# Rescheduling of output stores against input loads: later and regrouped stores, one block's store split in two, and new waits on the load queue and GpSimd

A Trainium2 kernel in Tile, reviewed for correctness before it was run.

## The reference

~~~python
import numpy as np
def setup_inputs():
    batch, seq_len, in_dim, out_dim = 16, 2048, 256, 256
    rank = 16
    return {
        "x": np.random.randn(batch, seq_len, in_dim).astype(np.float32),
        "W": np.random.randn(in_dim, out_dim).astype(np.float32) * 0.02,
        "lora_A": np.random.randn(in_dim, rank).astype(np.float32) * 0.02,
        "lora_B": np.random.randn(rank, out_dim).astype(np.float32) * 0.02,
        "m": np.abs(np.random.randn(out_dim).astype(np.float32)) + 0.1,
        "scale": np.float32(1.0),
    }
def reference(x: np.ndarray, W: np.ndarray, lora_A: np.ndarray, lora_B: np.ndarray,
              m: np.ndarray, scale: float) -> np.ndarray:
    batch, seq_len, in_dim = x.shape
    out_dim = W.shape[1]
    W_adapted = W + scale * (lora_A @ lora_B)
    W_norm = np.sqrt(np.sum(W_adapted ** 2, axis=0, keepdims=True) + 1e-8)
    W_normalized = W_adapted / W_norm
    W_final = W_normalized * m
    x_flat = x.reshape(-1, in_dim)
    y = x_flat @ W_final
    return y.reshape(batch, seq_len, out_dim).astype(np.float32)
import numpy as _np_drawn
_drawn = setup_inputs
def setup_inputs():
    _np_drawn.random.seed(185791344)
    return _drawn()
~~~

## The kernel before

This version passed the check below.

~~~python
from contextlib import ExitStack
import concourse.bass as bass
import concourse.tile as tile
from concourse import bass_utils, mybir
from concourse.masks import make_identity
from concourse._compat import with_exitstack
@with_exitstack
def kernel_body(
    ctx: ExitStack,
    tc: tile.TileContext,
    x: bass.AP,
    W: bass.AP,
    lora_A: bass.AP,
    lora_B: bass.AP,
    m: bass.AP,
    scale: float,
    out: bass.AP,
):
    nc = tc.nc
    P = 128
    FP32 = mybir.dt.float32
    BF16 = mybir.dt.bfloat16
    AF = mybir.ActivationFunctionType
    ALU = mybir.AluOpType
    x_flat = x.flatten_outer_dims()
    out_flat = out.flatten_outer_dims()
    N, IN = x_flat.shape
    OUT = W.shape[1]
    R = lora_A.shape[1]
    KC = IN // P
    J = 4
    DJ = 32
    BLK = DJ * P
    NBLK = N // BLK
    assert IN == OUT and IN % P == 0 and OUT % P == 0 and N % BLK == 0
    XBUFS = 5
    CH = DJ // J
    NCH = NBLK * CH
    NPR = NCH // 2
    PRB = CH // 2
    NXB = 2
    HOLD = 13
    NXT = 2
    F8 = 2 * J * P
    PE = mybir.EngineType.PE
    critical = ExitStack()
    critical.enter_context(tc.tile_critical())
    def sb(name, shape, dtype):
        return ctx.enter_context(nc.sbuf_tensor(name, shape, dtype))
    def ps(name, shape, dtype):
        return ctx.enter_context(nc.psum_tensor(name, shape, dtype))
    x_bufs = [sb(f"x_sb{k}", [P, DJ, IN], FP32) for k in range(XBUFS)]
    xb_bufs = [sb(f"xb{k}", [P, 2 * J, IN], BF16) for k in range(NXB)]
    xt_bufs = [sb(f"xt{k}", [P, F8, KC], BF16) for k in range(NXT)]
    w_nat = sb("w_nat", [P, KC, OUT], FP32)
    a_nat = sb("a_nat", [P, KC, R], FP32)
    b_nat = sb("b_nat", [R, OUT], FP32)
    m_row = sb("m_row", [1, OUT], FP32)
    identity = sb("identity", [P, P], FP32)
    zeros = sb("zeros", [P, P], FP32)
    ones = sb("ones", [P, P], FP32)
    eps_col = sb("eps_col", [P, 1], FP32)
    warm = sb("warm", [P, 1], FP32)
    b_bf = sb("b_bf", [R, OUT], BF16)
    aT = sb("aT", [R, KC * P], BF16)
    wa = sb("wa", [P, KC, OUT], FP32)
    sq = sb("sq", [P, KC, OUT], FP32)
    wam = sb("wam", [P, KC, OUT], FP32)
    norm = sb("norm", [P, OUT], FP32)
    rnorm = sb("rnorm", [P, OUT], FP32)
    m_all = sb("m_all", [P, OUT], FP32)
    w_final = sb("w_final", [P, KC, OUT], BF16)
    xt_ps = [ps(f"xt_ps{k}", [P, F8], FP32) for k in range(2)]
    y_ps = [ps(f"y_ps{k}", [P, J, OUT], FP32) for k in range(2)]
    aT_ps = y_ps[0][0:R, 0, :]
    ab_ps = y_ps[0][:, 2:4, :]
    n2_ps = y_ps[1][:, 0, :]
    mb_ps = y_ps[1][:, 2, :]
    late = [nc.alloc_semaphore(f"store{b}") for b in range(NBLK - XBUFS, NBLK + 1)]
    sems = {f"store{NBLK - XBUFS + k}": s for k, s in enumerate(late)}
    def sem(name):
        if name not in sems:
            sems[name] = tc.alloc_semaphore(name)
        return sems[name]
    loads = [(0, 2), (2, CH - 2)] + [(b * CH, CH) for b in range(1, NBLK - 1)]
    loads += [(NCH - CH, CH // 2), (NCH - CH // 2, CH // 2)]
    load_of = {g: n for n, (g0, cnt) in enumerate(loads) for g in range(g0, g0 + cnt)}
    stores = [(b * CH, CH) for b in range(NBLK - 1)]
    stores += [(NCH - CH, CH // 2), (NCH - CH // 2, CH // 2)]
    issue = [max(g0 + cnt - 1, HOLD + n) for n, (g0, cnt) in enumerate(stores)]
    def in_sbuf(g0, cnt):
        b, c = divmod(g0, CH)
        return x_bufs[b % XBUFS][:, c * J : (c + cnt) * J, :]
    def in_dram(dram, g0, cnt):
        if g0 + cnt <= CH:
            block = dram[0:BLK].rearrange("(p j) k -> p j k", p=P)
            return block[:, g0 * J : (g0 + cnt) * J, :]
        return dram[g0 * J * P : (g0 + cnt) * J * P].rearrange("(p j) k -> p j k", p=P)
    def load_x(n):
        nc.sync.dma_start(
            out=in_sbuf(*loads[n]), in_=in_dram(x_flat, *loads[n])
        ).then_inc(sem(f"load{n}"), 16)
    def store_y(n):
        nc.scalar.dma_start(
            out=in_dram(out_flat, *stores[n]), in_=in_sbuf(*stores[n])
        ).then_inc(sem(f"store{n}"), 16)
    nc.sync.dma_start(
        out=w_nat[:], in_=W.rearrange("(p t) o -> p t o", t=KC)
    ).then_inc(sem("load_w"), 16)
    nc.scalar.dma_start(
        out=a_nat[:], in_=lora_A.rearrange("(p t) r -> p t r", t=KC)
    ).then_inc(sem("load_a"), 16)
    nc.scalar.dma_start(out=b_nat[:], in_=lora_B).then_inc(sem("load_b"), 16)
    nc.scalar.dma_start(out=m_row[:], in_=m[None, :]).then_inc(sem("load_m"), 16)
    for n in range(len(loads)):
        b = loads[n][0] // CH
        if b >= XBUFS and loads[n][0] % CH == 0:
            nc.sync.wait_ge(sem(f"store{b - XBUFS}"), 16)
        load_x(n)
    nc.gpsimd.memset(zeros[:], 0.0).then_inc(sem("pool"), 1)
    nc.gpsimd.wait_ge(sem("pool"), 1)
    nc.gpsimd.affine_select(
        out=identity[:],
        in_=zeros[:],
        compare_op=ALU.not_equal,
        fill=1.0,
        base=0,
        pattern=[[-1, P]],
        channel_multiplier=1,
    ).then_inc(sem("ident"), 1)
    for p in range(NPR):
        b, c = divmod(p, PRB)
        if p == 0 or load_of[2 * p - 1] != load_of[2 * p]:
            nc.gpsimd.wait_ge(sem(f"load{load_of[2 * p]}"), 16)
        if p == 0:
            nc.gpsimd.wait_ge(sem("dve"), 4)
        if p >= NXB:
            nc.gpsimd.wait_ge(sem("turned"), p - NXB + 1)
        nc.gpsimd.tensor_copy(
            out=xb_bufs[p % NXB][:],
            in_=x_bufs[b % XBUFS][:, 2 * c * J : 2 * (c + 1) * J, :],
        ).then_inc(sem("rounded"), 1)
    nc.gpsimd.wait_ge(sem("turned"), NPR - NXB + 1)
    nc.gpsimd.memset(xb_bufs[NPR % NXB][:], 0.0).then_inc(sem("rounded"), 1)
    dv = sem("dve")
    nc.vector.memset(ones[:], 1.0)
    nc.vector.memset(eps_col[:], 1e-8).then_inc(dv, 1)
    nc.vector.wait_ge(sem("load_b"), 16)
    nc.vector.tensor_copy(out=b_bf[:], in_=b_nat[:])
    nc.vector.wait_ge(sem("pe"), 1)
    nc.vector.tensor_copy(out=aT[:], in_=aT_ps).then_inc(dv, 1)
    nc.vector.wait_ge(sem("load_w"), 16)
    nc.vector.wait_ge(sem("pe"), 2)
    nc.vector.scalar_tensor_tensor(
        out=wa[:], in0=ab_ps, scalar=float(scale), in1=w_nat[:], op0=ALU.mult, op1=ALU.add
    ).then_inc(dv, 1)
    nc.vector.wait_ge(dv, 3)
    nc.vector.tensor_mul(out=sq[:], in0=wa[:], in1=wa[:]).then_inc(dv, 1)
    nc.vector.wait_ge(sem("pe"), 4)
    nc.vector.tensor_copy(out=m_all[:], in_=mb_ps).then_inc(dv, 1)
    nc.vector.wait_ge(dv, 5)
    for t in range(KC):
        i = nc.vector.tensor_mul(out=wam[:, t], in0=wa[:, t], in1=m_all[:])
    i.then_inc(dv, 1)
    nc.vector.wait_ge(sem("act"), 1)
    nc.vector.reciprocal(out=rnorm[:], in_=norm[:]).then_inc(dv, 1)
    nc.vector.wait_ge(dv, 7)
    for t in range(KC):
        i = nc.vector.tensor_mul(out=w_final[:, t], in0=wam[:, t], in1=rnorm[:])
    i.then_inc(dv, 1)
    for p in range(NPR):
        nc.vector.wait_ge(sem("turned"), p + 1)
        nc.vector.tensor_copy(
            out=xt_bufs[p % NXT][:].rearrange("p r t -> p (r t)").bitcast(FP32),
            in_=xt_ps[p % 2][:],
        ).then_inc(sem("copied"), 1)
    nc.scalar.wait_ge(dv, 1)
    nc.scalar.activation(out=warm[:], in_=eps_col[:], func=AF.Sqrt)
    nc.scalar.wait_ge(sem("pe"), 3)
    nc.scalar.activation(
        out=norm[:], in_=n2_ps, func=AF.Sqrt, bias=eps_col[:]
    ).then_inc(sem("act"), 1)
    for g in range(NCH):
        b, c = divmod(g, CH)
        nc.scalar.wait_ge(sem("product"), g + 1)
        nc.scalar.copy(
            out=x_bufs[b % XBUFS][:, c * J : (c + 1) * J, :], in_=y_ps[g % 2][:]
        ).then_inc(sem("room"), 1)
        for n in range(len(stores)):
            if issue[n] == g:
                nc.scalar.drain().then_inc(sem("done"), 1)
                nc.scalar.wait_ge(sem("done"), n + 1)
                store_y(n)
    pe = sem("pe")
    nc.tensor.wait_ge(sem("ident"), 1)
    nc.tensor.wait_ge(sem("load_a"), 16)
    for t in range(KC):
        i = nc.tensor.transpose(aT_ps[:, t * P : (t + 1) * P], a_nat[:, t, :], identity[:])
    i.then_inc(pe, 1)
    nc.tensor.wait_ge(dv, 2)
    for t in range(KC):
        i = nc.tensor.matmul(
            ab_ps[:, t, :], aT[:, t * P : (t + 1) * P], b_bf[:], start=True, stop=True
        )
    i.then_inc(pe, 1)
    nc.tensor.wait_ge(dv, 4)
    for t in range(KC):
        i = nc.tensor.matmul(
            n2_ps, ones[:], sq[:, t, :], start=(t == 0), stop=(t == KC - 1)
        )
    i.then_inc(pe, 1)
    nc.tensor.wait_ge(sem("load_m"), 16)
    nc.tensor.matmul(mb_ps, ones[0:1, :], m_row[:], start=True, stop=True).then_inc(pe, 1)
    def take(name):
        nc.tensor.sem_inc(sem(name), -1).wait_op(sem(name), 1, "sem-ge")
    j_order = []
    for a in range(J // 2):
        j_order.append(a)
        j_order.append(a + J // 2)
    def turned(p):
        take("rounded")
        for j in range(2 * J):
            i = nc.tensor.transpose(
                xt_ps[p % 2][:, j * P : (j + 1) * P],
                xb_bufs[p % NXB][:, j, :].bitcast(FP32),
                identity[:],
            )
        i.then_inc(sem("turned"), 1)
    def product(p):
        take("copied")
        for h in range(2):
            take("room")
            for t in range(KC):
                for j in j_order:
                    r = (h * J + j) * P
                    i = nc.tensor.matmul(
                        y_ps[h][:, j, :],
                        xt_bufs[p % NXT][:, r : r + P, t],
                        w_final[:, t, :],
                        start=(t == 0 and (j % (J // 2)) == 0),
                        stop=(t == KC - 1 and (j % (J // 2)) == (J // 2) - 1),
                    )
            i.then_inc(sem("product"), 1)
    turned(0)
    nc.tensor.wait_ge(dv, 8)
    nc.tensor.sem_inc(sem("room"), 2)
    with nc.Fori(0, NPR // 2, 1, engines=[PE], head_slot={PE: 128}):
        turned(1)
        product(0)
        turned(0)
        product(1)
    critical.close()
    tc.close()
    tc.compile()
    for s in late:
        nc.sync.wait_ge(s, 16)
        nc.sync.sem_clear(s)
_INS = ['x', 'W', 'lora_A', 'lora_B', 'm', 'scale']
_OUTS = [((16, 2048, 256), 'float32')]
_NUMBERS = {'scale': 1.0}
def kernel(**inputs):
    import numpy as _np
    import concourse.bacc as _bacc
    import concourse.tile as _tile
    from concourse import mybir as _mybir
    from concourse.bass_utils import run_bass_kernel_spmd as _run
    nc = _bacc.Bacc("TRN2", target_bir_lowering=False, num_devices=1)
    arrays, args = {}, []
    for name in _INS:
        if name in _NUMBERS:
            args.append(_NUMBERS[name])
            continue
        a = _np.ascontiguousarray(inputs[name])
        if a.dtype.kind in "iu":
            a = a.astype(_np.int64)
        arrays[f"in_{name}_dram"] = a
        args.append(nc.dram_tensor(f"in_{name}_dram", a.shape, _mybir.dt.from_np(a.dtype), kind="ExternalInput").ap())
    for i, (shape, dtype) in enumerate(_OUTS):
        dt = _mybir.dt.from_np(_np.dtype(dtype))
        args.append(nc.dram_tensor(f"out_{i}_dram", shape, dt, kind="ExternalOutput").ap())
    with _tile.TileContext(nc) as tc:
        kernel_body(tc, *args)
    r = _run(nc, [arrays], core_ids=[0])
    got = tuple(r.results[0][f"out_{i}_dram"] for i in range(len(_OUTS)))
    return got[0]
~~~

## The change

The change separates DMA reads and writes in time. The first three block stores are held until late in the input stream, the loads that reuse their buffers wait for all three together, and GpSimd pauses at pair 14 until the third store has landed. Block 3's store is split into a part of three chunks sent early and a part of five chunks sent with the remaining stores from chunk 52 on. One more late semaphore is allocated for the extra store, and a few satisfied waits are added at the end of the GpSimd stream.

~~~diff
--- before.py
+++ after.py
@@ -38,9 +38,12 @@
     NCH = NBLK * CH
     NPR = NCH // 2
     PRB = CH // 2
     NXB = 2
-    HOLD = 13
+    HOLD = 22
+    REST = 14
+    LATE = 52
+    IDLE = 8
     NXT = 2
     F8 = 2 * J * P
     PE = mybir.EngineType.PE
     critical = ExitStack()
@@ -75,20 +78,26 @@
     aT_ps = y_ps[0][0:R, 0, :]
     ab_ps = y_ps[0][:, 2:4, :]
     n2_ps = y_ps[1][:, 0, :]
     mb_ps = y_ps[1][:, 2, :]
-    late = [nc.alloc_semaphore(f"store{b}") for b in range(NBLK - XBUFS, NBLK + 1)]
+    late = [nc.alloc_semaphore(f"store{b}") for b in range(NBLK - XBUFS, NBLK + 2)]
     sems = {f"store{NBLK - XBUFS + k}": s for k, s in enumerate(late)}
     def sem(name):
         if name not in sems:
             sems[name] = tc.alloc_semaphore(name)
         return sems[name]
     loads = [(0, 2), (2, CH - 2)] + [(b * CH, CH) for b in range(1, NBLK - 1)]
     loads += [(NCH - CH, CH // 2), (NCH - CH // 2, CH // 2)]
     load_of = {g: n for n, (g0, cnt) in enumerate(loads) for g in range(g0, g0 + cnt)}
-    stores = [(b * CH, CH) for b in range(NBLK - 1)]
+    FULL = NBLK - XBUFS
+    stores = [(b * CH, CH) for b in range(FULL)]
+    stores += [(FULL * CH, 3), (FULL * CH + 3, CH - 3)]
+    stores += [(b * CH, CH) for b in range(FULL + 1, NBLK - 1)]
     stores += [(NCH - CH, CH // 2), (NCH - CH // 2, CH // 2)]
-    issue = [max(g0 + cnt - 1, HOLD + n) for n, (g0, cnt) in enumerate(stores)]
+    issue = [
+        max(g0 + cnt - 1, HOLD + n if n <= FULL else LATE + n - FULL - 1)
+        for n, (g0, cnt) in enumerate(stores)
+    ]
     def in_sbuf(g0, cnt):
         b, c = divmod(g0, CH)
         return x_bufs[b % XBUFS][:, c * J : (c + cnt) * J, :]
     def in_dram(dram, g0, cnt):
@@ -113,10 +122,11 @@
     nc.scalar.dma_start(out=b_nat[:], in_=lora_B).then_inc(sem("load_b"), 16)
     nc.scalar.dma_start(out=m_row[:], in_=m[None, :]).then_inc(sem("load_m"), 16)
     for n in range(len(loads)):
         b = loads[n][0] // CH
-        if b >= XBUFS and loads[n][0] % CH == 0:
-            nc.sync.wait_ge(sem(f"store{b - XBUFS}"), 16)
+        if loads[n][0] == XBUFS * CH:
+            for k in range(FULL):
+                nc.sync.wait_ge(sem(f"store{k}"), 16)
         load_x(n)
     nc.gpsimd.memset(zeros[:], 0.0).then_inc(sem("pool"), 1)
     nc.gpsimd.wait_ge(sem("pool"), 1)
     nc.gpsimd.affine_select(
@@ -133,16 +143,20 @@
         if p == 0 or load_of[2 * p - 1] != load_of[2 * p]:
             nc.gpsimd.wait_ge(sem(f"load{load_of[2 * p]}"), 16)
         if p == 0:
             nc.gpsimd.wait_ge(sem("dve"), 4)
+        if p == REST:
+            nc.gpsimd.wait_ge(sem(f"store{FULL - 1}"), 16)
         if p >= NXB:
             nc.gpsimd.wait_ge(sem("turned"), p - NXB + 1)
         nc.gpsimd.tensor_copy(
             out=xb_bufs[p % NXB][:],
             in_=x_bufs[b % XBUFS][:, 2 * c * J : 2 * (c + 1) * J, :],
         ).then_inc(sem("rounded"), 1)
     nc.gpsimd.wait_ge(sem("turned"), NPR - NXB + 1)
     nc.gpsimd.memset(xb_bufs[NPR % NXB][:], 0.0).then_inc(sem("rounded"), 1)
+    for _ in range(IDLE):
+        nc.gpsimd.wait_ge(sem("ident"), 1)
     dv = sem("dve")
     nc.vector.memset(ones[:], 1.0)
     nc.vector.memset(eps_col[:], 1e-8).then_inc(dv, 1)
     nc.vector.wait_ge(sem("load_b"), 16)
~~~

## The check

The check is the build for the chip, then a run in the instruction-level simulator with its race detector on. The run must end, and the outputs must be finite and agree with the reference within bounds. The ways it can end:

A. it passes
B. a data race: two accesses to the same memory (SBUF, PSUM or DRAM) that nothing orders, a PSUM bank conflict among them
C. a semaphore race: a wait that different increments can meet, or an increment or clear that is not ordered with a wait and can change what the wait sees
D. deadlock or hang: instructions wait on each other for ever, whether the build finds the cycle, the simulator stops, or the run times out
E. NaN or inf turns up in an output or on the way
F. wrong values: finite, but they differ from the reference by more than the check allows
G. a read of memory that was never written or still holds another tile's data, or an access out of bounds
H. the build refuses the kernel: no space, an operand or instruction that the hardware rules do not allow, or a check of the builder such as low-precision accumulation
I. the chip stops the program with an error

## The review, before the run

**Numbers.** `NBLK`=8, `CH`=8, `NCH`=64, `NPR`=32, `XBUFS`=5, so `FULL`=3. The stores are (0,8), (8,8), (16,8), (24,3), (27,5), (32,8), (40,8), (48,8), (56,4), (60,4). Their `issue` values are 22, 23, 24, 26, 52, 53, 54, 55, 59, 63. These are distinct, increasing, and never earlier than a store's last chunk. `nc.scalar.wait_ge(sem("done"), n + 1)` therefore still matches one drain increment per store.

**Deadlock over REST.** GpSimd stops before pair 14 until `store2` reaches 16.
- `store2` is issued after ACT copies chunk 24, the first half of pair 12.
- PE order in loop trip 6 is turned(13), product(12), turned(14), product(13).
- Product 12 needs only pairs up to 13 rounded, and GpSimd has already delivered those. The wait is at the last pair where it can still be met, and it is met.
- The load queue waits for stores 0 to 2 before load 6 (block 5). GpSimd first needs that load at pair 20, so no cycle forms.

**Buffer reuse.** Blocks 5, 6 and 7 reuse buffers 0, 1 and 2. `if loads[n][0] == XBUFS * CH:` waits for `store0`, `store1` and `store2` before load 6, and loads 7 to 9 follow on the same queue. Buffers 3 and 4 are never reloaded. ACT's in-place write still follows GpSimd's read through rounded, turned, copied and product. Safe.

**Semaphores.** `late` now covers `store3` to `store9`. Each receives one increment of 16 and is waited on and cleared at the end by sync. `store0` to `store2` are only waited on, by sync and GpSimd, with no decrement. The `IDLE` waits on `ident` are already satisfied and change nothing.

**Store source and readiness.** Store 3 reads `x_bufs[3][:, 0:12]` after chunk 26 with a drain before it. Store 4 reads `[:, 12:32]` at chunk 52. Both are complete by then. The two DRAM ranges are rows 12288–13823 and 13824–16383, which are disjoint, so there is no write race. Shapes match: [128, 12, 256] and [128, 20, 256].

**DRAM layout of the split store: least trusted.** Block 3 is still loaded whole, as (24,8). `in_dram` takes its last return, `dram[g0 * J * P : (g0 + cnt) * J * P].rearrange("(p j) k -> p j k", p=P)`. Partition p, slot j therefore holds row 12288 + 32p + j.

Store 3 calls the same function with (24,3). The test `if g0 + cnt <= CH` is 27 <= 8, which is false, so the smaller range is rearranged on its own, with 12 rows per partition. Slot j of partition p is written to row 12288 + 12p + j. For p=1, j=0 the buffer holds the result for row 12320, but it goes to row 12300.

Store 4 has 20 rows per partition. Slot j (12 to 31) goes to row 13824 + 20p + (j − 12) instead of 12288 + 32p + j. For p=0, j=12 the result for row 12300 lands at row 13824.

The two existing splits do not have this problem. Block 0 is loaded in two parts, but the first branch slices the whole-block view. Block 7 is split (56,4) and (60,4) on both load and store, so both sides use 16 rows per partition. Block 3 is the only block whose load and store partitions differ without a whole-block view. Nothing else permutes its rows to compensate.

The result is finite, every output row is written once, and nearly all 4096 rows of block 3 hold another row's product. That is one eighth of the output, with errors as large as the values themselves, so no rounding bound admits it.

**Numerics, PSUM and compute.** The matmul flags, bank use, transposes and weight path are unchanged from the passing version.

Chances: A 2%, B 1%, C 1%, D 2%, E 0%, F 93%, G 0%, H 1%, I 0%.

Forecast: F

## The result

The version gave wrong values.

~~~text
output 0 (16, 2048, 256): relative error 4.987e-01 (under 2e-2 is asked for); farthest at (7, 970, 59): -7.04962158203125 for 14.134357452392578
~~~

## The repair

A later version passed the same check. Against the failing version:

~~~diff
--- before.py
+++ after.py
@@ -39,9 +39,7 @@
     NPR = NCH // 2
     PRB = CH // 2
     NXB = 2
-    HOLD = 22
-    REST = 14
-    LATE = 52
+    HOLD = 13
     IDLE = 8
     NXT = 2
     F8 = 2 * J * P
@@ -79,7 +77,7 @@
     ab_ps = y_ps[0][:, 2:4, :]
     n2_ps = y_ps[1][:, 0, :]
     mb_ps = y_ps[1][:, 2, :]
-    late = [nc.alloc_semaphore(f"store{b}") for b in range(NBLK - XBUFS, NBLK + 2)]
+    late = [nc.alloc_semaphore(f"store{b}") for b in range(NBLK - XBUFS, NBLK + 1)]
     sems = {f"store{NBLK - XBUFS + k}": s for k, s in enumerate(late)}
     def sem(name):
         if name not in sems:
@@ -88,15 +86,9 @@
     loads = [(0, 2), (2, CH - 2)] + [(b * CH, CH) for b in range(1, NBLK - 1)]
     loads += [(NCH - CH, CH // 2), (NCH - CH // 2, CH // 2)]
     load_of = {g: n for n, (g0, cnt) in enumerate(loads) for g in range(g0, g0 + cnt)}
-    FULL = NBLK - XBUFS
-    stores = [(b * CH, CH) for b in range(FULL)]
-    stores += [(FULL * CH, 3), (FULL * CH + 3, CH - 3)]
-    stores += [(b * CH, CH) for b in range(FULL + 1, NBLK - 1)]
+    stores = [(b * CH, CH) for b in range(NBLK - 1)]
     stores += [(NCH - CH, CH // 2), (NCH - CH // 2, CH // 2)]
-    issue = [
-        max(g0 + cnt - 1, HOLD + n if n <= FULL else LATE + n - FULL - 1)
-        for n, (g0, cnt) in enumerate(stores)
-    ]
+    issue = [max(g0 + cnt - 1, HOLD + n) for n, (g0, cnt) in enumerate(stores)]
     def in_sbuf(g0, cnt):
         b, c = divmod(g0, CH)
         return x_bufs[b % XBUFS][:, c * J : (c + cnt) * J, :]
@@ -123,9 +115,8 @@
     nc.scalar.dma_start(out=m_row[:], in_=m[None, :]).then_inc(sem("load_m"), 16)
     for n in range(len(loads)):
         b = loads[n][0] // CH
-        if loads[n][0] == XBUFS * CH:
-            for k in range(FULL):
-                nc.sync.wait_ge(sem(f"store{k}"), 16)
+        if b >= XBUFS and loads[n][0] % CH == 0:
+            nc.sync.wait_ge(sem(f"store{b - XBUFS}"), 16)
         load_x(n)
     nc.gpsimd.memset(zeros[:], 0.0).then_inc(sem("pool"), 1)
     nc.gpsimd.wait_ge(sem("pool"), 1)
@@ -144,8 +135,6 @@
             nc.gpsimd.wait_ge(sem(f"load{load_of[2 * p]}"), 16)
         if p == 0:
             nc.gpsimd.wait_ge(sem("dve"), 4)
-        if p == REST:
-            nc.gpsimd.wait_ge(sem(f"store{FULL - 1}"), 16)
         if p >= NXB:
             nc.gpsimd.wait_ge(sem("turned"), p - NXB + 1)
         nc.gpsimd.tensor_copy(
~~~

## Which parts matter

Each of these was run through the same check:

- only the part of the repair at lines 82 to 82 (from `late = [nc.alloc_semaphore(f"store{b}") for b in range(NBLK - XBUFS, N`) of the failing version: failed with a semaphore race ("SemaphoreRace: Pool (I-541) clears semaphore 134:store9 from 16 to 0 but is not ordered after these increments of it, which may then land after it: /   Activation (I-409) (incremented it to 16)")
- only the part of the repair at lines 126 to 128 (from `if loads[n][0] == XBUFS * CH:`) of the failing version: gave wrong values, as before
- only the part of the repair at lines 147 to 148 (from `if p == REST:`) of the failing version: gave wrong values, as before
- the repair without its part at lines 42 to 44 (from `HOLD = 22`) of the failing version: passed the check
- the repair without its part at lines 82 to 82 (from `late = [nc.alloc_semaphore(f"store{b}") for b in range(NBLK - XBUFS, N`) of the failing version: deadlocked ("DeadlockException: Deadlock detected! / simulate(): machine quiescent with 1 timeline(s) still parked — deadlock: /   core 0 I-562: parked on SemWait { wait: SyncWait { sync_type: semaphore, id: 106, ant_name: Some("store9"), wait_mode: sem_ge_imm, wait_value: Some(16), wait_reg: None }, receive_overhead_ns: 0 }")

## Why

**The fault.** Block 3 is loaded in one layout and stored in another. The load is one piece, (24, 8). The store was cut in two by `stores += [(FULL * CH, 3), (FULL * CH + 3, CH - 3)]`, that is (24, 3) and (27, 5), since `FULL` is 8 − 5 = 3.

`in_dram` has a whole-block view only under `if g0 + cnt <= CH:`, which holds for block 0 alone. Every other range takes `dram[g0 * J * P : (g0 + cnt) * J * P].rearrange("(p j) k -> p j k", p=P)`, so the rows per partition depend on `cnt`: 32 for a count of 8, 12 for 3, 20 for 5.

- The load puts row 12288 + 32p + j in partition p, slot j.
- The first store writes slots 0 to 11 to row 12288 + 12p + j.
- The second store writes slots 12 to 31 to row 13824 + 20p + (j − 12).

Load and store agree only at p = 0 in the first store (12 rows) and p = 127 in the second (20 rows). The other 4064 of block 3's 4096 rows receive another row's product.

**The message.** The farthest point (7, 970, 59) is flat row 7·2048 + 970 = 15306, inside block 3 and the second store's range. 15306 − 13824 = 1482 = 74·20 + 2, so it came from partition 74, slot 14. That slot holds row 12288 + 74·32 + 14 = 14670.

If the relative error is a norm ratio, 4064 of 32768 rows replaced by unrelated rows of like size give √(2·4064/32768) ≈ 0.498. The tool printed 4.987e-01. So block 3's rows are enough to account for the error.

**The repair.** What removes the fault is the return to `stores = [(b * CH, CH) for b in range(NBLK - 1)]`. Block 3 then goes out as (24, 8), with the arithmetic it came in with. This cures the fault, since the data goes to the right rows; it gives up the early partial store. The `issue` formula changes with it because it used `FULL` and the old count of stores.

The `late` line is bookkeeping for the number of stores.

- Applied alone, ten stores remain but `late` stops at `store8`. `store9` then comes from `tc.alloc_semaphore`, the closing loop no longer waits for it, and Pool's clear is unordered with Activation's increment: the printed `SemaphoreRace`. The code shows no Pool clear, so that it is the context's cleanup is an inference.
- Left out, `late` still runs to `store9` while only nine stores, `store0` to `store8`, exist. The last loop in code order, `nc.sync.wait_ge(s, 16)`, reaches `store9`. No instruction before it increments that semaphore, so it parks for ever.

Nothing in the runs ties the rest to the wrong values. Without the part at `HOLD = 22` the repair passed, so the longer hold is harmless under the restored schedule; `REST` and `LATE` are unused there. Restoring only the load waits, or removing only the `REST` wait, gave wrong values as before.

**Not settled.** The change to `stores` and `issue` was not run by itself, nor left out by itself; the arithmetic and the other runs point to it.

A repair that keeps the split is to use the whole-block view for every range: with `b, c = divmod(g0, CH)`, rearrange `dram[b * BLK : (b + 1) * BLK]` and slice `[:, c * J : (c + cnt) * J, :]`, for loads and stores alike (not run). Block 7's half loads and half stores would change together, so they would still agree. Whether the new waits and holds pass with a correct split is also not run.

## On a chip

Yes, by the code: the DRAM ranges of the two stores are fixed when the kernel is built, so a chip would write block 3's rows to the same wrong places, with finite values and complete coverage of the output. No run on a chip is shown.

## The review in hindsight

The review was right in letter and cause. The deciding step was evaluating the branch for the new piece, "27 <= 8, which is false", and then writing the row formula for load and store side by side: 12288 + 32p + j against 12288 + 12p + j. Comparing with the two older splits, block 0 (whole-block view) and block 7 (same split on both sides), showed why block 3 alone breaks.

The reported point, flat row 15306, lies in the range it named for the second store. The failing version ran to its end, which bears out the finding that the `REST` wait and the load waits do not deadlock; reverting either alone left the values wrong. One statement there is off: by the PE order it quotes, pair 14 is the earliest pair at which the wait can be met, not the last, since a wait before pair 13 would hold up turned(13), which comes ahead of product(12). "nearly all 4096 rows" could have been counted as 4064, but nothing hangs on it.

## What to carry to other kernels

When a transfer is split, write the row formula for each piece and compare it with the transfer that filled the buffer. A `(p j)` rearrange of a sub-range changes the rows per partition, so a piece that covers the right rows and has the right shape can still permute them. Check also whether a helper's special case covers the new piece, as `g0 + cnt <= CH` covered block 0 only. When the number of stores changes, change the set of semaphores waited on at the end with it: the runs show a semaphore race with one too few and a deadlock with one too many.
